# Two-layer hybrid SSD and gated-linear-attention network with modulated RMS normalization

A Trainium2 kernel in Tile, and a series of changes to it. Each change is traced through the code, then its result is given.

The kernel runs two layers over 512 feature-major tokens held in `hT`; each layer normalizes and modulates into `u`, runs two `ssd_in`/`ssd_scan` groups and four `gla_head` heads, projects the results back with `out_part`, and ends with a squared-ReLU feed-forward. TensorE multiplies hi/lo split `F32R` operands into four "acc" banks, while transposes and scan products use four "sp" banks. VectorE and ScalarE evacuate these banks into `hT` and into SBUF tiles such as those of the per-layer pool `mp`, whose tags "t", "bc", "s", "A" and "cv" have fixed slot counts. Most weights arrive by DMA through `wp`, three slots per tag, and pending `ada` blocks that fill `mods` are interleaved between weight blocks. Tile generates the semaphores, and a tile whose tag is full waits for an earlier tile's last reader.

## The inputs

The reference program's inputs, by name, type and shape:

~~~text
x: float32 [1, 256, 1024]
c: float32 [1, 1024]
ctx: float32 [1, 256, 1024]
c_ctx: float32 [1024]
w_ada: float32 [2, 1024, 6144]
b_ada: float32 [2, 6144]
norm1_g: float32 [2, 1024]
w_in: float32 [2, 1024, 5696]
conv_w: float32 [2, 3, 3, 1536]
conv_b: float32 [2, 1536]
dt_bias: float32 [2, 2, 16]
a_log: float32 [2, 2, 16]
d_skip: float32 [2, 2, 16]
ssd_norm_g: float32 [2, 1024]
gla_w2: float32 [2, 2, 16, 512]
gla_b2: float32 [2, 2, 512]
gla_norm_g: float32 [2, 256]
w_out: float32 [2, 2048, 1024]
norm2_g: float32 [2, 1024]
w_ff1: float32 [2, 1024, 4096]
w_ff2: float32 [2, 4096, 1024]
final_norm_g: float32 [1024]
~~~

## The kernel

This version passes the check below.

~~~python
from contextlib import ExitStack
import concourse.bass as bass
import concourse.tile as tile
from concourse import mybir
from concourse.masks import make_identity
from concourse._compat import with_exitstack
F32 = mybir.dt.float32
BF16 = mybir.dt.bfloat16
F32R = mybir.dt.float32r
I32 = mybir.dt.int32
AF = mybir.ActivationFunctionType
ALU = mybir.AluOpType
PSUM = bass.MemoryType.PSUM
P = 128
D = 1024
KD = D // P
T = 512
EPS = 1e-6
C_Z, C_X, C_B, C_C, C_DT, C_Q, C_K, C_V, C_R, C_GA = (
    0, 1024, 2048, 2304, 2560, 2592, 3104, 3616, 4640, 5664)
@with_exitstack
def hybrid_kernel(ctx, tc, x, c, ctx_in, c_ctx, w_ada, b_ada, norm1_g, w_in, conv_w, conv_b,
                  dt_bias, a_log, d_skip, ssd_norm_g, gla_w2, gla_b2, gla_norm_g, w_out,
                  norm2_g, w_ff1, w_ff2, final_norm_g, out):
    nc = tc.nc
    V, S, G, PE = nc.vector, nc.scalar, nc.gpsimd, nc.tensor
    cp = ctx.enter_context(tc.tile_pool(name="cp", bufs=1))
    wp = ctx.enter_context(tc.tile_pool(name="wp", bufs=3))
    acc = ctx.enter_context(tc.tile_pool(name="acc", bufs=4, space=PSUM))
    spp = ctx.enter_context(tc.tile_pool(name="spp", bufs=4, space=PSUM))
    AHEAD = 700
    uid = [0]
    pool = [None]
    def nm(s):
        uid[0] += 1
        return f"{s}{uid[0]}"
    def spt():
        return spp.tile([P, 512], F32, tag="sp", name=nm("sp"))
    def act_(o, i, f, **kw):
        return S.activation(o, i, f, **kw)
    ident = cp.tile([P, P], F32, name="ident")
    make_identity(nc, ident)
    ones = cp.tile([P, 1], F32, name="ones")
    V.memset(ones, 1.0)
    mle_i = cp.tile([P, P], I32, name="mle_i")
    mge_i = cp.tile([P, P], I32, name="mge_i")
    mle = cp.tile([P, P], F32, name="mle")
    mge = cp.tile([P, P], F32, name="mge")
    for t_, sgn in ((mle_i, 1), (mle, 1), (mge_i, -1), (mge, -1)):
        G.memset(t_, 1)
        G.affine_select(t_, t_, pattern=[[sgn, P]], compare_op=ALU.is_ge, fill=0.0, base=0,
                        channel_multiplier=-sgn)
    m128 = cp.tile([P, 513], BF16, name="m128")
    m64 = cp.tile([P, 513], BF16, name="m64")
    for t_, s_ in ((m128, 128), (m64, 64)):
        V.memset(t_, 1.0)
        V.memset(t_[:, 0:513:s_], 0.0)
    sel = cp.tile([P, 48], F32R, name="sel")
    V.tensor_tensor(sel, ident[:, 0:48], ident[:, 64:112], op=ALU.add)
    comb = cp.tile([P, 2], F32, name="comb")
    V.tensor_tensor(comb, ident[:, 0:2], ident[:, 32:34], op=ALU.add)
    V.tensor_tensor(comb, comb, ident[:, 64:66], op=ALU.add)
    V.tensor_tensor(comb, comb, ident[:, 96:98], op=ALU.add)
    hT = cp.tile([P, KD, T], F32, name="hT")
    mods = [cp.tile([P, 48, 2], F32, name=f"mod{l}") for l in range(2)]
    gc1 = [cp.tile([P, KD, 2], F32, name=f"gc1_{l}") for l in range(2)]
    gc2 = [cp.tile([P, KD, 2], F32, name=f"gc2_{l}") for l in range(2)]
    cs = cp.tile([P, KD, 32], F32, name="cs")
    dtb = [cp.tile([48, 1], F32, name=f"dtb{l}") for l in range(2)]
    acol = [cp.tile([48, 1], F32, name=f"acol{l}") for l in range(2)]
    dsk = [cp.tile([P, 16], F32, name=f"dsk{l}") for l in range(2)]
    pA = cp.tile([P, P], F32, name="pA")
    pB = [cp.tile([P, 108], F32, name=f"pB{l}") for l in range(2)]
    pD = cp.tile([P, 84], F32, name="pD")
    with tc.tile_pool(name="st", bufs=1) as st:
        rD = st.tile([84, P], F32, name="rD")
        ld = S.dma_start
        ld(rD[0:8], c.rearrange("a (f p) -> (a f) p", p=P))
        ld(rD[8:16], c_ctx.rearrange("(f p) -> f p", p=P))
        ld(rD[16:40], conv_b.rearrange("l (f p) -> (l f) p", p=P))
        ld(rD[40:56], ssd_norm_g.rearrange("l (f p) -> (l f) p", p=P))
        ld(rD[56:72], gla_b2.rearrange("l d (f p) -> (l d f) p", p=P))
        ld(rD[72:80], final_norm_g.rearrange("(f p) -> f p", p=P))
        ld(rD[80:84], gla_norm_g.rearrange("l (f p) -> (l f) p", p=P))
        xr = []
        for i in range(4):
            xt = st.tile([P, D], F32, name=f"xr{i}")
            src = ctx_in[0] if i < 2 else x[0]
            ld(xt, src[(i % 2) * P:(i % 2 + 1) * P, :])
            xr.append(xt)
        rA = st.tile([P, P], F32, name="rA")
        ld(rA[0:96], b_ada.rearrange("l (f p) -> (l f) p", p=P))
        ld(rA[96:112], norm1_g.rearrange("l (f p) -> (l f) p", p=P))
        ld(rA[112:128], norm2_g.rearrange("l (f p) -> (l f) p", p=P))
        rB = [st.tile([108, P], F32, name=f"rB{l}") for l in range(2)]
        for l in range(2):
            ld(rB[l], conv_w[l].rearrange("a b (f p) -> (a b f) p", p=P))
        dr = st.tile([P, 2, 2, 16], F32, name="dr")
        ld(dr, d_skip.unsqueeze(0).to_broadcast([P, 2, 2, 16]))
        for l in range(2):
            V.tensor_tensor(dsk[l], dr[:, l, 0, :], dr[:, l, 1, :], op=ALU.add)
            V.memset(dtb[l], 0.0)
            V.memset(acol[l], 0.0)
            for d in range(2):
                ld(dtb[l][32 * d:32 * d + 16], dt_bias[l, d].unsqueeze(1))
                ld(acol[l][32 * d:32 * d + 16], a_log[l, d].unsqueeze(1))
            act_(acol[l], acol[l], AF.Exp)
            V.tensor_scalar_mul(acol[l], acol[l], -1.0)
        def cols(dst, rows, n):
            ps = spt()
            PE.transpose(ps[:, 0:n], rows[0:n], ident[0:n, 0:n])
            V.tensor_copy(dst, ps[:, 0:n])
        cols(pD, rD, 84)
        V.memset(cs, 0.0)
        act_(cs[:, :, 0], pD[:, 0:8], AF.Silu)
        act_(cs[:, :, 1], pD[:, 8:16], AF.Silu)
        cols(pA, rA, P)
        for l in range(2):
            cols(pB[l], rB[l], 108)
        for f in range(KD):
            ps = spt()
            for i in range(4):
                PE.transpose(ps[:, i * P:(i + 1) * P], xr[i][:, f * P:(f + 1) * P], ident)
            V.tensor_copy(hT[:, f, :], ps)
    def bada(l, f):
        return pA[:, l * 48 + f:l * 48 + f + 1]
    cb_col = lambda l, f: pD[:, 16 + l * 12 + f:17 + l * 12 + f]
    sn_col = lambda l, f: pD[:, 40 + l * 8 + f:41 + l * 8 + f]
    b2_col = lambda l, d, h: pD[:, 56 + (l * 2 + d) * 4 + h:57 + (l * 2 + d) * 4 + h]
    fin_col = lambda f: pD[:, 72 + f:73 + f]
    gn_col = lambda l, f: pD[:, 80 + l * 2 + f:81 + l * 2 + f]
    cw_col = lambda l, ky, kx, f: pB[l][:, (ky * 3 + kx) * 12 + f:(ky * 3 + kx) * 12 + f + 1]
    def wraw(src, nk, ncol):
        raw = wp.tile([P, nk, ncol], F32, tag="wraw", name=nm("wr"))
        nc.sync.dma_start(raw, src.rearrange("(k p) c -> p k c", p=P))
        return raw
    def wsplit(raw, nk, ncol):
        hi = wp.tile([P, nk, ncol], F32R, tag="whi", name=nm("wh"))
        lo = wp.tile([P, nk, ncol], F32R, tag="wlo", name=nm("wl"))
        act_(hi, raw, AF.Copy)
        V.tensor_tensor(lo, raw, hi.bitcast(F32), op=ALU.subtract)
        return hi, lo
    fill = []
    nblk = [0]
    def filler():
        if fill and nblk[0] >= 4:
            nblk[0] = 0
            ada(*fill.pop(0))
    def wblock(src, nk, ncol):
        nblk[0] += 1
        with tc.high_priority(offset=AHEAD):
            return wsplit(wraw(src, nk, ncol), nk, ncol)
    def mm3(ps, a, b, start, stop):
        PE.matmul(ps, lhsT=a[0], rhs=b[0], start=start, stop=False)
        PE.matmul(ps, lhsT=a[0], rhs=b[1], start=False, stop=False)
        PE.matmul(ps, lhsT=a[1], rhs=b[0], start=False, stop=stop)
    def ada(l, blocks, rb=2):
        for b in blocks:
            ps = acc.tile([P, 512], F32, tag="acc", name=nm("acc"))
            for half in range(8 // rb):
                src = w_ada[l, half * rb * P:(half + 1) * rb * P, b * 512:b * 512 + 512]
                if rb == 2:
                    raw = wraw(src, rb, 512)
                else:
                    raw = pool[0].tile([P, rb, 512], F32, tag="wada", name=nm("wa"))
                    nc.sync.dma_start(raw, src.rearrange("(k p) c -> p k c", p=P))
                for kk in range(rb):
                    k = half * rb + kk
                    j = k % 4
                    PE.matmul(ps[32 * j:32 * j + 32, :], lhsT=cs[:, k, :], rhs=raw[:, kk, :],
                              start=k < 4, stop=k >= 4, tile_position=(0, 32 * j))
            part = cp.tile([P, 512], F32, tag="part", name=nm("ada"))
            act_(part, ps, AF.Copy)
            p2 = acc.tile([P, 512], F32, tag="acc", name=nm("acc"))
            for i in range(4):
                PE.matmul(p2[:, 2 * i:2 * i + 2], lhsT=part[:, i * P:(i + 1) * P], rhs=comb,
                          start=True, stop=True)
            V.tensor_tensor(mods[l][:, b * 4:b * 4 + 4, :],
                            p2[:, 0:8].rearrange("p (a b) -> p a b", b=2),
                            pA[:, l * 48 + b * 4:l * 48 + b * 4 + 4].unsqueeze(2).to_broadcast([P, 4, 2]),
                            op=ALU.add)
    def gains(l, which):
        gc = (gc1, gc2)[which][l]
        s0 = 8 + 24 * which
        g0 = 96 + 16 * which + 8 * l
        V.scalar_tensor_tensor(gc, mods[l][:, s0:s0 + 8, :], 1.0,
                               pA[:, g0:g0 + 8].unsqueeze(2).to_broadcast([P, KD, 2]),
                               op0=ALU.add, op1=ALU.mult)
        return gc
    def rsqrt(src, n, mean, eps=EPS):
        v = cp.tile([P, n], F32, tag=f"rsv{n}", name=nm("rsv"), bufs=3)
        y = cp.tile([P, n], F32, tag=f"rsy{n}", name=nm("rsy"), bufs=3)
        t_ = cp.tile([P, n], F32, tag=f"rst{n}", name=nm("rst"), bufs=3)
        V.tensor_scalar(v, src, mean, eps, op0=ALU.mult, op1=ALU.add)
        act_(t_, v, AF.Ln)
        act_(y, t_, AF.Exp, scale=-0.5)
        V.tensor_tensor(t_, y, y, op=ALU.mult)
        V.tensor_tensor(t_, t_, v, op=ALU.mult)
        V.tensor_scalar(t_, t_, -0.5, 1.5, op0=ALU.mult, op1=ALU.add)
        V.tensor_tensor(y, y, t_, op=ALU.mult)
        return y
    def rms_stats(t0):
        n = (T - t0) // P
        ss = spt()
        for f in range(KD):
            sq = pool[0].tile([P, T], F32, tag="t", name=nm("sq"))
            act_(sq[:, t0:T], hT[:, f, t0:T], AF.Square)
            for i in range(n):
                PE.matmul(ss[:, i:i + 1], lhsT=sq[:, t0 + i * P:t0 + (i + 1) * P], rhs=ones,
                          start=f == 0 and i == 0, stop=f == KD - 1 and i == n - 1)
        return rsqrt(ss[:, 0:n], n, 1.0 / D)
    def segs(t0):
        return [(0, 256, 1), (256, 512, 0)] if t0 == 0 else [(256, 512, 0)]
    def norm_u(l, which, t0):
        y = rms_stats(t0)
        n = (T - t0) // P
        gc = gains(l, which)
        bc = spt()
        for i in range(n):
            PE.matmul(bc[:, t0 + i * P:t0 + (i + 1) * P], lhsT=y[:, i:i + 1].to_broadcast([P, P]),
                      rhs=ident, start=True, stop=True)
        u = []
        for f in range(KD):
            uh = pool[0].tile([P, T], F32R, tag="t", name=nm("uh"))
            ul = pool[0].tile([P, T], F32R, tag="t", name=nm("ul"))
            t_ = pool[0].tile([P, T], F32, tag="t", name=nm("nt"))
            V.tensor_tensor(t_[:, t0:T], hT[:, f, t0:T], bc[:, t0:T], op=ALU.mult)
            for a, b, v in segs(t0):
                V.tensor_scalar(t_[:, a:b], t_[:, a:b], gc[:, f, v:v + 1],
                                mods[l][:, 24 * which + f, v:v + 1], op0=ALU.mult, op1=ALU.add)
            act_(uh[:, t0:T], t_[:, t0:T], AF.Copy)
            V.tensor_tensor(ul[:, t0:T], t_[:, t0:T], uh[:, t0:T].bitcast(F32), op=ALU.subtract)
            u.append((uh, ul))
        return u
    def usl(u, k, a, b):
        return (u[k][0][:, a:b], u[k][1][:, a:b])
    def wsl(w, k, a, b):
        return (w[0][:, k, a:b], w[1][:, k, a:b])
    def proj_fm(w, u, c0, n, t0, evac, nk=KD):
        ncol = 256 if n % 256 == 0 else 128
        bk = 1024 // ncol
        for b in range(n // ncol):
            filler()
            cc = c0 + b * ncol
            ws = [wblock(w[i * bk * P:(i + 1) * bk * P, cc:cc + ncol], bk, ncol) for i in range(nk // bk)]
            for f in range(ncol // P):
                ps = acc.tile([P, T], F32, tag="acc", name=nm("acc"))
                for k in range(nk):
                    mm3(ps[:, t0:T], wsl(ws[k // bk], k % bk, f * P, (f + 1) * P), usl(u, k, t0, T),
                        k == 0, k == nk - 1)
                with tc.high_priority(offset=AHEAD):
                    evac(b * (ncol // P) + f, ps)
    def proj_fk(w, u, c0, t0, evac, f0=0):
        pss = [acc.tile([P, T], F32, tag="acc", name=nm("acc")) for _ in range(4)]
        for b in range(4):
            wb = wblock(w[b * 2 * P:(b + 1) * 2 * P, c0:c0 + 512], 2, 512)
            for kk in range(2):
                k = b * 2 + kk
                for f in range(4):
                    mm3(pss[f][:, t0:T], wsl(wb, kk, f * P, (f + 1) * P), usl(u, k, t0, T), k == 0, k == KD - 1)
        for f in range(4):
            with tc.high_priority(offset=AHEAD):
                evac(f0 + f, pss[f])
    def proj_tm(w, u, c0, t0, evac):
        filler()
        tl = list(range(t0 // P, 4))
        pss = {i: acc.tile([P, T], F32, tag="acc", name=nm("acc")) for i in tl}
        for b in range(4):
            wb = wblock(w[b * 2 * P:(b + 1) * 2 * P, c0:c0 + 512], 2, 512)
            for i in tl:
                for kk in range(2):
                    k = b * 2 + kk
                    mm3(pss[i], usl(u, k, i * P, (i + 1) * P), wsl(wb, kk, 0, 512), k == 0, k == KD - 1)
        for i in tl:
            with tc.high_priority(offset=AHEAD):
                evac(i, pss[i])
    def small(l, u):
        wv = w_in[l].rearrange("(k p) c -> p k c", p=P)
        w2 = mp.tile([112, 512], F32, tag="w2", name=nm("w2"), bufs=1)
        ps = acc.tile([P, T], F32, tag="acc", name=nm("acc"))
        for b in range(2):
            raw = wp.tile([P, 4, 112], F32, tag="wraw", name=nm("wr"))
            G.memset(raw, 0.0)
            for d in range(2):
                ks = slice(4 * b, 4 * b + 4)
                nc.sync.dma_start(raw[:, :, 32 * d:32 * d + 16], wv[:, ks, C_DT + 16 * d:C_DT + 16 * d + 16])
                nc.sync.dma_start(raw[:, :, 64 + 32 * d:80 + 32 * d], wv[:, ks, C_GA + 16 * d:C_GA + 16 * d + 16])
            hi, lo = wsplit(raw, 4, 112)
            for kk in range(4):
                k = 4 * b + kk
                mm3(ps[0:112], (hi[:, kk, :], lo[:, kk, :]), usl(u, k, 0, T), k == 0, k == KD - 1)
        for d in range(2):
            nc.sync.dma_start(w2[64 + 32 * d:80 + 32 * d, :], gla_w2[l, d])
        ga = mp.tile([112, T], F32, tag="ga", name=nm("ga"), bufs=1)
        act_(ga[64:112], ps[64:112], AF.Copy)
        sA = mp.tile([112, T], F32, tag="t", name=nm("sA"))
        sB = mp.tile([112, T], F32, tag="t", name=nm("sB"))
        t1 = mp.tile([48, T], F32, tag="t", name=nm("t1"))
        t2 = mp.tile([48, T], F32, tag="t", name=nm("t2"))
        ahl = mp.tile([112, T], F32R, tag="ahl", name=nm("ahl"), bufs=1)
        V.memset(sA[32:64], 0.0)
        V.memset(sB[32:64], 0.0)
        act_(t1, ps[0:48], AF.Identity, bias=dtb[l][:, 0:1])
        act_(t2, ps[0:48], AF.Abs, bias=dtb[l][:, 0:1])
        act_(t2, t2, AF.Exp, scale=-1.0)
        act_(t2, t2, AF.Ln, bias=1.0)
        V.scalar_tensor_tensor(t1, t1, 0.0, t2, op0=ALU.max, op1=ALU.add)
        act_(sA[64:112], t1, AF.Copy)
        V.tensor_scalar(t2, t1, acol[l][:, 0:1], None, op0=ALU.mult)
        V.tensor_tensor_scan(sA[0:32], m128[0:32, 0:T], t2[0:32], 0.0, op0=ALU.mult, op1=ALU.add)
        V.tensor_tensor_scan(sA[32:48][:, ::-1], m128[32:48, 1:T + 1][:, ::-1], t2[32:48][:, ::-1], 0.0,
                             op0=ALU.mult, op1=ALU.add)
        V.tensor_copy(ahl, m128[0:112, 0:T])
        act_(ahl[0:48], sA[0:48], AF.Copy)
        V.tensor_tensor(ahl[64:112], sA[0:48], ahl[0:48].bitcast(F32), op=ALU.subtract)
        act_(sB[0:48], sA[0:48], AF.Exp)
        a3 = sA.rearrange("p (i t) -> p i t", t=P)
        t3 = t2.rearrange("p (i t) -> p i t", t=P)
        V.tensor_tensor(t3[0:32], a3[0:32, :, P - 1:P].to_broadcast([32, 4, P]), a3[0:32], op=ALU.subtract)
        V.tensor_tensor(t3[32:48], a3[32:48, :, 0:1].to_broadcast([16, 4, P]), a3[32:48], op=ALU.subtract)
        act_(t2, t2, AF.Exp)
        V.tensor_tensor(sB[64:112], t2, t1, op=ALU.mult)
        tms = []
        for s_ in (sA, sB):
            pt = spt()
            for i in range(4):
                PE.transpose(pt[:, i * 112:i * 112 + 112], s_[:, i * P:(i + 1) * P], ident[0:112, 0:112])
            tm = mp.tile([P, 4, 112], F32, tag=f"tm{len(tms)}", name=nm("tm"), bufs=1)
            act_(tm, pt[:, 0:448].rearrange("p (i r) -> p i r", r=112), AF.Copy)
            tms.append(tm)
        naf = mp.tile([P, 4, 16], F32, tag="naf", name=nm("naf"), bufs=1)
        V.tensor_scalar_mul(naf, tms[0][:, :, 0:16], -1.0)
        decs = []
        for d in range(2):
            pd = spt()
            row = P - 1 if d == 0 else 0
            for i in range(4):
                PE.matmul(pd[:, i * 16:i * 16 + 16], lhsT=ident[:, row:row + 1].to_broadcast([P, P]),
                          rhs=tms[1][:, i, 32 * d:32 * d + 16], start=True, stop=True)
            dec = mp.tile([P, 4, 16], F32, tag=f"dec{d}", name=nm("dec"), bufs=1)
            V.tensor_copy(dec, pd[:, 0:64].rearrange("p (i r) -> p i r", r=16))
            decs.append(dec)
        return dict(ga=ga, w2=w2, ahl=ahl, tm1=tms[0], naf=naf, tm2=tms[1], dec=decs)
    def mt(n="t"):
        return mp.tile([P, T], F32, tag="t", name=nm(n))
    def bt_(n="b"):
        return mp.tile([P, T], F32, tag="bc", bufs=7, name=nm(n))
    def sc(n="s"):
        return mp.tile([P, T], F32, tag="s", bufs=NS, name=nm(n))
    def conv(l, f, ps, t0, dst):
        a = mp.tile([P, T], F32, tag="cv", bufs=NC, name=nm("cv"))
        act_(a[:, t0:T], ps[:, t0:T], AF.Identity, bias=cb_col(l, f), scale=cw_col(l, 1, 1, f))
        if t0 == 0:
            for kx, o0, i0 in ((0, 1, 0), (2, 0, 1)):
                V.scalar_tensor_tensor(a[:, o0:o0 + 255], ps[:, i0:i0 + 255], cw_col(l, 1, kx, f),
                                       a[:, o0:o0 + 255], op0=ALU.mult, op1=ALU.add)
        a3 = a[:, 256:512].rearrange("p (y x) -> p y x", x=64)
        p3 = ps[:, 256:512].rearrange("p (y x) -> p y x", x=64)
        for ky in range(3):
            for kx in range(3):
                if ky == 1 and kx == 1:
                    continue
                y0, y1 = max(0, 1 - ky), min(4, 5 - ky)
                x0, x1 = max(0, 1 - kx), min(64, 65 - kx)
                V.scalar_tensor_tensor(a3[:, y0:y1, x0:x1],
                                       p3[:, y0 + ky - 1:y1 + ky - 1, x0 + kx - 1:x1 + kx - 1],
                                       cw_col(l, ky, kx, f), a3[:, y0:y1, x0:x1],
                                       op0=ALU.mult, op1=ALU.add)
        dst = a if dst is None else dst
        act_(dst[:, t0:T], a[:, t0:T], AF.Silu)
        return dst
    def bcast(ap, n):
        return ap.unsqueeze(2).to_broadcast([ap.shape[0], ap.shape[1], n])
    def to_tok(src, dst):
        ps = spt()
        for i in range(4):
            PE.transpose(ps[:, i * P:(i + 1) * P], src[:, i * P:(i + 1) * P], ident)
        act_(dst, ps.rearrange("p (i c) -> p i c", c=P), AF.Copy)
    def to_heads(slabs, tl, gcol):
        t0 = tl[0] * P
        ps = spt()
        for i in tl:
            PE.transpose(ps[:, i * P:(i + 1) * P], slabs(i), ident)
        hh = mp.tile([P, T], F32R, tag="t", name=nm("hh"))
        hl = mp.tile([P, T], F32R, tag="t", name=nm("hl"))
        act_(hh[:, t0:T], ps[:, t0:T], AF.Copy, scale=gcol)
        V.scalar_tensor_tensor(hl[:, t0:T], ps[:, t0:T], gcol, hh[:, t0:T].bitcast(F32),
                               op0=ALU.mult, op1=ALU.subtract)
        return hh, hl
    def ssd_in(l, g, u, t0, after=None):
        r = {}
        xt = mp.tile([P, 4, 512], F32, tag="A", bufs=NA, name=nm("xt"))
        r["x"] = xt
        def evX(f, ps):
            sx = conv(l, g * 4 + f, ps, 0, None)
            to_tok(sx, xt[:, :, f * P:(f + 1) * P])
        if after is not None:
            proj_fk(w_in[l], u, C_X + g * 512, 0, evX)
            r["sm"] = after()
        else:
            proj_fm(w_in[l], u, C_X + g * 512, 512, 0, evX)
        r["B"] = bt_("BT")
        r["C"] = bt_("CT")
        bt = bt_("Bt").rearrange("p (i c) -> p i c", c=P)
        r["Bt"] = bt
        def evB(f, ps):
            conv(l, 8 + g, ps, 0, r["B"])
            to_tok(r["B"], bt)
        proj_fm(w_in[l], u, C_B + g * P, P, 0, evB)
        proj_fm(w_in[l], u, C_C + g * P, P, t0, lambda f, ps: conv(l, 10 + g, ps, t0, r["C"]))
        zt = mp.tile([P, 4, 512], F32, tag="A", bufs=NA, name=nm("zt"))
        r["z"] = zt
        proj_tm(w_in[l], u, C_Z + g * 512, t0, lambda i, ps: act_(zt[:, i, :], ps, AF.Silu))
        return r
    def ssd_scan(l, g, r, sm, t0):
        tl = list(range(t0 // P, 4))
        n = len(tl)
        BT, CT, Bt, xt, zt = r["B"], r["C"], r["Bt"], r["x"], r["z"]
        tm1, tm2, dec, ahl, naf = sm["tm1"], sm["tm2"], sm["dec"], sm["ahl"], sm["naf"]
        x4 = xt.rearrange("p i (h q) -> p i h q", q=64)
        y = mp.tile([P, 4, 512], F32, tag="A", bufs=NA, name=nm("y"))
        H = {}
        for d, order in ((0, (0, 1, 2, 3)), (1, (1, 0, 3, 2))):
            prev = None
            hst = mp.tile([P, 3, 512], F32, tag="A", bufs=NA, name=nm("H"))
            for idx, i in enumerate(order):
                H[d, i] = prev
                if idx == 3:
                    break
                xw = sc("xw")
                V.tensor_tensor(xw.rearrange("p (h q) -> p h q", q=64), x4[:, i],
                                bcast(tm2[:, i, 64 + 32 * d + 8 * g:72 + 32 * d + 8 * g], 64), op=ALU.mult)
                ps = spt()
                PE.matmul(ps, lhsT=Bt[:, i, :], rhs=xw, start=True, stop=True)
                nh = hst[:, idx]
                if prev is None:
                    act_(nh, ps, AF.Copy)
                else:
                    V.tensor_tensor(nh.rearrange("p (h q) -> p h q", q=64),
                                    prev.rearrange("p (h q) -> p h q", q=64),
                                    bcast(dec[d][:, i, 8 * g:8 * g + 8], 64), op=ALU.mult)
                    V.tensor_tensor(nh, nh, ps, op=ALU.add)
                prev = nh
        for hh in range(8):
            act_(y[:, tl[0]:4, hh * 64:hh * 64 + 64], xt[:, tl[0]:4, hh * 64:hh * 64 + 64], AF.Copy,
                 scale=dsk[l][:, g * 8 + hh:g * 8 + hh + 1])
        for i in tl:
            for d in range(2):
                if H[d, i] is None:
                    continue
                ps = spt()
                PE.matmul(ps, lhsT=CT[:, i * P:(i + 1) * P], rhs=H[d, i], start=True, stop=True)
                e = bcast(tm2[:, i, 32 * d + 8 * g:32 * d + 8 * g + 8], 64)
                t_ = sc("yo")
                V.tensor_tensor(t_.rearrange("p (h q) -> p h q", q=64),
                                ps.rearrange("p (h q) -> p h q", q=64), e, op=ALU.mult)
                V.tensor_tensor(y[:, i], y[:, i], t_, op=ALU.add)
        pc = spt()
        for i in tl:
            PE.matmul(pc[:, i * P:(i + 1) * P], lhsT=BT[:, i * P:(i + 1) * P], rhs=CT[:, i * P:(i + 1) * P],
                      start=True, stop=True)
        cbf, cbb = sc("cbf"), sc("cbb")
        def v3(t_):
            return t_[:, t0:T].rearrange("p (i t) -> p i t", t=P)
        for dst, m in ((cbf, mle), (cbb, mge)):
            V.tensor_tensor(v3(dst), v3(pc), m.unsqueeze(1).to_broadcast([P, n, P]), op=ALU.mult)
        for hp in range(4):
            py = spt()
            for hh in range(2):
                hg = g * 8 + hp * 2 + hh
                gm = sc("gm")
                w = sc("w")
                for d in range(2):
                    pa = spt()
                    rr = 32 * d + hg
                    PE.matmul(pa[:, t0:T], lhsT=sel[0:112, rr:rr + 1].to_broadcast([112, P]),
                              rhs=ahl[:, t0:T], start=True, stop=True)
                    if d == 0:
                        for i in tl:
                            sl = slice(i * P, (i + 1) * P)
                            act_(gm[:, sl], pa[:, sl], AF.Identity, bias=naf[:, i, hg:hg + 1])
                    else:
                        for i in tl:
                            sl = slice(i * P, (i + 1) * P)
                            V.scalar_tensor_tensor(gm[:, sl], pa[:, sl], tm1[:, i, rr:rr + 1], gm[:, sl],
                                                   op0=ALU.subtract, op1=ALU.min)
                act_(gm[:, t0:T], gm[:, t0:T], AF.Exp)
                for i in tl:
                    sl = slice(i * P, (i + 1) * P)
                    act_(w[:, sl], cbf[:, sl], AF.Copy, scale=tm1[:, i, 64 + hg:65 + hg])
                    V.scalar_tensor_tensor(w[:, sl], cbb[:, sl], tm1[:, i, 96 + hg:97 + hg], w[:, sl],
                                           op0=ALU.mult, op1=ALU.add)
                V.tensor_tensor(w[:, t0:T], w[:, t0:T], gm[:, t0:T], op=ALU.mult)
                for i in tl:
                    PE.matmul(py[:, i * P + hh * 64:i * P + hh * 64 + 64], lhsT=w[:, i * P:(i + 1) * P],
                              rhs=xt[:, i, hp * P + hh * 64:hp * P + hh * 64 + 64], start=True, stop=True)
            yv = y[:, tl[0]:4, hp * P:(hp + 1) * P]
            V.tensor_tensor(yv, v3(py), yv, op=ALU.add)
        ss = cp.tile([P, 4], F32, tag="ss", name=nm("ss"), bufs=2)
        for i in tl:
            V.tensor_tensor(y[:, i], y[:, i], zt[:, i], op=ALU.mult)
            act_(sc("sq"), y[:, i], AF.Square, accum_out=ss[:, i:i + 1])
        rs = rsqrt(ss[:, tl[0]:4], n, 1.0 / 512)
        for i in tl:
            V.tensor_scalar(y[:, i], y[:, i], rs[:, i - tl[0]:i - tl[0] + 1], None, op0=ALU.mult)
        return [to_heads(lambda i: y[:, i, f * P:(f + 1) * P], tl, sn_col(l, g * 4 + f)) for f in range(4)]
    def gla_in(l, p, u, t0):
        r = {"q": [], "k": []}
        def ev(key, t0_):
            def f_(f, ps):
                t_ = bt_(key)
                act_(t_[:, t0_:T], ps[:, t0_:T], AF.Copy)
                r[key].append(t_)
            return f_
        proj_fm(w_in[l], u, C_K + p * 256, 256, 0, ev("k", 0))
        proj_fm(w_in[l], u, C_Q + p * 256, 256, t0, ev("q", t0))
        vt = mp.tile([P, 4, 512], F32, tag="A", bufs=NA, name=nm("vt"))
        rt = mp.tile([P, 4, 512], F32, tag="A", bufs=NA, name=nm("rt"))
        proj_tm(w_in[l], u, C_V + p * 512, 0, lambda i, ps: act_(vt[:, i, :], ps, AF.Copy))
        proj_tm(w_in[l], u, C_R + p * 512, t0, lambda i, ps: act_(rt[:, i, :], ps, AF.Silu))
        r["v"], r["r"] = vt, rt
        return r
    def gla_head(l, h, r, sm, t0):
        hh = h % 2
        tl = list(range(t0 // P, 4))
        n = len(tl)
        i0 = tl[0]
        q, k, vt, rt = r["q"][hh], r["k"][hh], r["v"], r["r"]
        vsl = lambda i: vt[:, i, hh * 256:hh * 256 + 256]
        ql, kl, dc = [], [], []
        def v4(t_):
            return t_.rearrange("p (i s t) -> p i s t", s=2, t=64)
        for d in range(2):
            pg = spt()
            PE.matmul(pg, lhsT=sm["w2"][64 + 32 * d:80 + 32 * d, h * P:(h + 1) * P],
                      rhs=sm["ga"][64 + 32 * d:80 + 32 * d, :], start=True, stop=True)
            t1, t2 = sc("g1"), sc("g2")
            b2 = b2_col(l, d, h)
            V.tensor_scalar(t1, pg, b2, 0.0, op0=ALU.add, op1=ALU.min)
            act_(t2, pg, AF.Abs, bias=b2)
            act_(t2, t2, AF.Exp, scale=-1.0)
            act_(t2, t2, AF.Ln, bias=1.0)
            V.tensor_tensor(t1, t1, t2, op=ALU.subtract)
            if d == 0:
                V.tensor_tensor_scan(t2, m64[:, 0:T], t1, 0.0, op0=ALU.mult, op1=ALU.add)
            else:
                V.tensor_tensor_scan(t2[:, ::-1], m64[:, 1:T + 1][:, ::-1], t1[:, ::-1], 0.0,
                                     op0=ALU.mult, op1=ALU.add)
            act_(t1, t2, AF.Exp, scale=1.0 / 16)
            act_(t2, t2, AF.Exp, scale=-1.0 / 16)
            dd = mp.tile([P, 4, 2], F32, tag="dd", name=nm("dd"), bufs=4)
            e4 = v4(t1)
            V.tensor_copy(dd, e4[:, :, :, 63 if d == 0 else 0])
            qk = mp.tile([P, 2, 4, 3, 64], F32, tag="A", bufs=NA, name=nm("qk"))
            qq, kk = qk[:, 0], qk[:, 1]
            for s in range(2):
                V.scalar_tensor_tensor(qq[:, i0:4, 2 * s, :], v4(q)[:, i0:4, s], float(P) ** -0.5,
                                       e4[:, i0:4, s], op0=ALU.mult, op1=ALU.mult)
            V.tensor_tensor(kk[:, :, 0:3:2, :], v4(k), v4(t2), op=ALU.mult)
            first, second = (0, 1) if d == 0 else (1, 0)
            V.tensor_tensor(qq[:, i0:4, 1, :], qq[:, i0:4, 2 * second, :],
                            bcast(dd[:, i0:4, first], 64), op=ALU.mult)
            V.tensor_tensor(kk[:, :, 1, :], kk[:, :, 2 * first, :], bcast(dd[:, :, first], 64), op=ALU.mult)
            ql.append(qq.rearrange("p i s t -> p i (s t)"))
            kl.append(kk.rearrange("p i s t -> p i (s t)"))
            dc.append(dd)
        St = {}
        sst = mp.tile([P, 2, 3, 256], F32, tag="A", bufs=NA, name=nm("St"))
        for d, order in ((0, (0, 1, 2, 3)), (1, (1, 0, 3, 2))):
            ko = 64 if d == 0 else 0
            pk = spt()
            km = sc("km")
            o3 = order[:3]
            for i in o3:
                PE.transpose(pk[:, i * P:(i + 1) * P], kl[d][:, i, ko:ko + P], ident)
            lo_, hi_ = min(o3) * P, (max(o3) + 1) * P
            if d == 0:
                act_(km[:, lo_:hi_], pk[:, lo_:hi_], AF.Copy)
            else:
                act_(km[:, 0:256], pk[:, 0:256], AF.Copy)
                act_(km[:, 384:512], pk[:, 384:512], AF.Copy)
            prev = None
            first, second = (0, 1) if d == 0 else (1, 0)
            for idx, i in enumerate(order):
                St[d, i] = prev
                if idx == 3:
                    break
                ps = spt()
                PE.matmul(ps[:, 0:256], lhsT=km[:, i * P:(i + 1) * P], rhs=vsl(i), start=True, stop=True)
                ns = sst[:, d, idx]
                d1 = dc[d][:, i, first:first + 1]
                d2 = dc[d][:, i, second:second + 1]
                if prev is None:
                    act_(ns, ps[:, 0:256], AF.Copy, scale=d2)
                else:
                    V.scalar_tensor_tensor(ns, prev, d1, ps[:, 0:256], op0=ALU.mult, op1=ALU.add)
                    V.tensor_scalar(ns, ns, d2, None, op0=ALU.mult)
                prev = ns
        att = []
        for d in range(2):
            pa = spt()
            for i in tl:
                for s in range(2):
                    PE.matmul(pa[64 * s:64 * s + 64, i * P:(i + 1) * P], lhsT=kl[d][:, i, 128 * s:128 * s + 64],
                              rhs=ql[d][:, i, 64 * s:64 * s + P], start=True, stop=True,
                              tile_position=(0, 64 * s))
            at = sc("at")
            G.memset(at, 0.0)
            m = mle_i if d == 0 else mge_i
            V.copy_predicated(at[:, t0:T].rearrange("p (i t) -> p i t", t=P),
                              m.unsqueeze(1).to_broadcast([P, n, P]),
                              pa[:, t0:T].rearrange("p (i t) -> p i t", t=P))
            att.append(at)
        V.tensor_tensor(att[0][:, t0:T], att[0][:, t0:T], att[1][:, t0:T], op=ALU.add)
        ss = cp.tile([P, 4], F32, tag="ss", name=nm("ss"), bufs=2)
        pos, ozs = {}, {}
        for i in tl:
            if i % 2 == 0:
                po = spt()
            p_ = po[:, (i % 2) * 256:(i % 2) * 256 + 256]
            pos[i] = p_
            ops = [(att[0][:, i * P:(i + 1) * P], vsl(i))]
            for d in range(2):
                if St[d, i] is not None:
                    ops.append((ql[d][:, i, 64 * d:64 * d + P], St[d, i]))
            for j, (a, b) in enumerate(ops):
                PE.matmul(p_, lhsT=a, rhs=b, start=j == 0, stop=j == len(ops) - 1)
            if i % 2 == 0:
                oz = sc("oz").rearrange("p (i c) -> p i c", c=256)
            ozs[i] = oz
            act_(oz[:, i % 2], p_, AF.Square, accum_out=ss[:, i:i + 1])
        rs = rsqrt(ss[:, i0:4], n, 1.0 / 256)
        for i in tl:
            V.scalar_tensor_tensor(ozs[i][:, i % 2], pos[i], rs[:, i - i0:i - i0 + 1], rt[:, i, hh * 256:hh * 256 + 256],
                                   op0=ALU.mult, op1=ALU.mult)
        return [to_heads(lambda i: ozs[i][:, i % 2, f * P:(f + 1) * P], tl, gn_col(l, f)) for f in range(2)]
    def add_res(l, which, t0):
        def ev(f, ps):
            for a, b, v in segs(t0):
                V.scalar_tensor_tensor(hT[:, f, a:b], ps[:, a:b], mods[l][:, 16 + 24 * which + f, v:v + 1],
                                       hT[:, f, a:b], op0=ALU.mult, op1=ALU.add)
        return ev
    def out_part(l, row0, hd, t0):
        proj_fm(w_out[l, row0:row0 + 512], hd, 0, D, t0, add_res(l, 0, t0), nk=4)
    def ff(l, u, t0):
        for qt in range(4):
            hid = []
            def ev(f, ps):
                hh = fp.tile([P, T], F32R, tag="t", name=nm("fh"))
                hl = fp.tile([P, T], F32R, tag="t", name=nm("fl"))
                t_ = fp.tile([P, T], F32, tag="t", name=nm("ft"))
                act_(t_[:, t0:T], ps[:, t0:T], AF.Relu)
                act_(hh[:, t0:T], t_[:, t0:T], AF.Square)
                V.tensor_tensor(t_[:, t0:T], t_[:, t0:T], t_[:, t0:T], op=ALU.mult)
                V.tensor_tensor(hl[:, t0:T], t_[:, t0:T], hh[:, t0:T].bitcast(F32), op=ALU.subtract)
                hid.append((hh, hl))
            if qt == 0:
                proj_fk(w_ff1[l], u, 0, t0, ev)
                proj_fm(w_ff1[l], u, 512, 512, t0, ev)
            else:
                proj_fm(w_ff1[l], u, qt * 1024, 1024, t0, ev)
            proj_fm(w_ff2[l, qt * 1024:(qt + 1) * 1024], hid, 0, D, t0, add_res(l, 1, t0))
    NA, NT, NS, NC = 6, 25, 8, 3
    with tc.tile_pool(name="sa", bufs=6, reuse_waits="tile") as sa:
        pool[0] = sa
        ada(0, range(0, 4), 4)
    for l in range(2):
        t0 = 0 if l == 0 else 256
        with tc.tile_pool(name=f"mp{l}", bufs=NT, reuse_waits="tile") as mp:
            pool[0] = mp
            if l == 0:
                fill += [(0, (b,)) for b in range(4, 12)]
            u = norm_u(l, 0, 0)
            s0 = ssd_in(l, 0, u, t0, lambda: small(l, u))
            sm = s0["sm"]
            hs0 = ssd_scan(l, 0, s0, sm, t0)
            s1 = ssd_in(l, 1, u, t0)
            hs1 = ssd_scan(l, 1, s1, sm, t0)
            out_part(l, 0, hs0, t0)
            g0 = gla_in(l, 0, u, t0)
            hg0 = gla_head(l, 0, g0, sm, t0) + gla_head(l, 1, g0, sm, t0)
            g1 = gla_in(l, 1, u, t0)
            hg1 = gla_head(l, 2, g1, sm, t0) + gla_head(l, 3, g1, sm, t0)
            out_part(l, 512, hs1, t0)
            out_part(l, 1024, hg0, t0)
            out_part(l, 1536, hg1, t0)
            while fill:
                ada(*fill.pop(0))
        with tc.tile_pool(name=f"fp{l}", bufs=56, reuse_waits="tile") as fp:
            pool[0] = fp
            if l == 0:
                fill += [(1, (b,)) for b in range(12)]
            u = norm_u(l, 1, t0)
            ff(l, u, t0)
            while fill:
                ada(*fill.pop(0))
    with tc.tile_pool(name="op", bufs=4, reuse_waits="tile") as op:
        pool[0] = op
        pts = []
        for i in range(2):
            for b in range(2):
                pts.append((i, b, acc.tile([P, T], F32, tag="acc", name=nm("acc"))))
        for f in range(KD):
            V.tensor_scalar(hT[:, f, 0:256], hT[:, f, 256:T], fin_col(f), None, op0=ALU.mult)
            for i, b, ps in pts:
                if f // 4 == b:
                    PE.transpose(ps[:, f % 4 * P:f % 4 * P + P], hT[:, f, i * P:(i + 1) * P], ident)
        y = rms_stats(256)
        for i, b, ps in pts:
            ot = op.tile([P, 512], F32, tag="ot", name=nm("ot"))
            if b == 0:
                V.tensor_scalar(ot, ps, y[:, i:i + 1], None, op0=ALU.mult)
            else:
                act_(ot, ps, AF.Copy, scale=y[:, i:i + 1])
            nc.sync.dma_start(out[0, i * P:(i + 1) * P, b * 512:(b + 1) * 512], ot)
_INS = ['x', 'c', 'ctx', 'c_ctx', 'w_ada', 'b_ada', 'norm1_g', 'w_in', 'conv_w', 'conv_b', 'dt_bias', 'a_log',
        'd_skip', 'ssd_norm_g', 'gla_w2', 'gla_b2', 'gla_norm_g', 'w_out', 'norm2_g', 'w_ff1', 'w_ff2',
        'final_norm_g']
_OUTS = [((1, 256, 1024), 'float32')]
def kernel(**inputs):
    import numpy as _np
    import concourse.bacc as _bacc
    import concourse.tile as _tile
    from concourse import mybir as _mybir
    from concourse.bass_utils import run_bass_kernel_spmd as _run
    nc = _bacc.Bacc("TRN2", target_bir_lowering=False, num_devices=1)
    arrays, args = {}, []
    for name in _INS:
        a = _np.ascontiguousarray(inputs[name])
        arrays[f"in_{name}_dram"] = a
        args.append(nc.dram_tensor(f"in_{name}_dram", a.shape, _mybir.dt.from_np(a.dtype), kind="ExternalInput").ap())
    for i, (shape, dtype) in enumerate(_OUTS):
        dt = _mybir.dt.from_np(_np.dtype(dtype))
        args.append(nc.dram_tensor(f"out_{i}_dram", shape, dt, kind="ExternalOutput").ap())
    with _tile.TileContext(nc) as tc:
        hybrid_kernel(tc, *args)
    r = _run(nc, [arrays], core_ids=[0])
    got = tuple(r.results[0][f"out_{i}_dram"] for i in range(len(_OUTS)))
    return got[0]
~~~

## The check

Each version is built for the chip and then run in the instruction-level simulator with its race detector on. The run must end, and the outputs must be finite and agree with the reference within bounds. A version can fail by a data race (a PSUM bank conflict among them), a semaphore race, a deadlock, NaN or inf, wrong values, a read of memory that it has not written, or a refusal by the build. The simulator fills memory that was never written with NaN and refuses most reads of bytes that still belong to an earlier tile. Tile gives a tile its slot at its first write; tiles of one tag take their slots in the order in which the code first writes them, while other ready work may be reordered; a deadlock over slots is found when the kernel is built.

## Change 1, to the kernel above

~~~diff
--- before.py
+++ after.py
@@ -142,12 +142,10 @@
         return hi, lo
     fill = []
     nblk = [0]
-    def filler():
-        if fill and nblk[0] >= 4:
-            nblk[0] = 0
-            ada(*fill.pop(0))
     def wblock(src, nk, ncol):
         nblk[0] += 1
+        if fill and nblk[0] % 4 == 0:
+            ada(*fill.pop(0))
         with tc.high_priority(offset=AHEAD):
             return wsplit(wraw(src, nk, ncol), nk, ncol)
     def mm3(ps, a, b, start, stop):
@@ -156,7 +154,7 @@
         PE.matmul(ps, lhsT=a[1], rhs=b[0], start=False, stop=stop)
     def ada(l, blocks, rb=2):
         for b in blocks:
-            ps = acc.tile([P, 512], F32, tag="acc", name=nm("acc"))
+            ps = spt()
             for half in range(8 // rb):
                 src = w_ada[l, half * rb * P:(half + 1) * rb * P, b * 512:b * 512 + 512]
                 if rb == 2:
@@ -171,7 +169,7 @@
                               start=k < 4, stop=k >= 4, tile_position=(0, 32 * j))
             part = cp.tile([P, 512], F32, tag="part", name=nm("ada"))
             act_(part, ps, AF.Copy)
-            p2 = acc.tile([P, 512], F32, tag="acc", name=nm("acc"))
+            p2 = spt()
             for i in range(4):
                 PE.matmul(p2[:, 2 * i:2 * i + 2], lhsT=part[:, i * P:(i + 1) * P], rhs=comb,
                           start=True, stop=True)
@@ -240,7 +238,6 @@
         ncol = 256 if n % 256 == 0 else 128
         bk = 1024 // ncol
         for b in range(n // ncol):
-            filler()
             cc = c0 + b * ncol
             ws = [wblock(w[i * bk * P:(i + 1) * bk * P, cc:cc + ncol], bk, ncol) for i in range(nk // bk)]
             for f in range(ncol // P):
@@ -262,7 +259,6 @@
             with tc.high_priority(offset=AHEAD):
                 evac(f0 + f, pss[f])
     def proj_tm(w, u, c0, t0, evac):
-        filler()
         tl = list(range(t0 // P, 4))
         pss = {i: acc.tile([P, T], F32, tag="acc", name=nm("acc")) for i in tl}
         for b in range(4):
~~~

The change drops `filler`, has `wblock` emit one pending `ada` block at every fourth call, and moves `ada`'s `ps` and `p2` from the `acc` pool to `spt()`. Two things are to be checked: whether the four "sp" slots always free up for `ada`'s tiles and the evacuation transposes, and whether `mods[0]` columns 16–23 are written before `add_res` reads them.

`u` keeps 8 pairs, 16 of the 25 "t" slots, until the last `gla_in`, and `hs0` keeps 8. The second `ssd_scan` ends in four `to_heads` calls, each with `ps = spt()`. Their transposes fill all four "sp" slots; the first `hh` takes "t" slot 25, the first `hl` waits, and each `ps` stays held for an unwritten `hl`. Only `hs0` can return a "t" slot.

`wblock` runs 10 times per `ssd_in`, so call 24 is the fourth column block of `out_part` on `hs0`, and `nblk[0] % 4 == 0` puts an `ada` block in front of its weights. That `ada`'s `ps` needs a fifth "sp" slot. Three of its four raw tiles fill "wraw", and the `w_out` block queues behind the fourth. So `hs0`'s last matmuls lack weights, "t" stays full and the four `ps` tiles stay held: a closed circle.

Columns 16–23 are blocks 4 and 5, emitted at calls 4 and 8, before `out_part`; that place holds. The build ends in a deadlock.

Verdict: it deadlocks.

Result: the version deadlocked.

~~~text
DeadlockException: Deadlock detected!
Tile wr431_2409 (needed by I-2410, InstDMACopy from kernel.py::135) is waiting for a slot of tag 'wraw' of pool 'wp' (bufs=3); all of that tag's slots are held by wr428_2397, wr429_2401, wr430_2405.
Tile hl402_2258 (needed by I-2260, InstTensorScalarPtr from kernel.py::383) is waiting for a slot of tag 't' of pool 'mp0' (bufs=25); all of that tag's slots are held by hh238_1376, hh241_1385, hh244_1394, hh247_1403, hh401_2257, hl239_1377, hl242_1386, hl245_1395, hl248_1404, uh46_383, uh49_391, uh52_399, uh55_407, uh58_415, uh61_423, uh64_431, uh67_439, ul47_384, ul50_392, ul53_400, ul56_408, ul59_416, ul62_424, ul65_432, ul68_440.
[cut]
~~~

## Change 2, to the kernel above

~~~diff
--- before.py
+++ after.py
@@ -399,9 +399,9 @@
             r["sm"] = after()
         else:
             proj_fm(w_in[l], u, C_X + g * 512, 512, 0, evX)
-        r["B"] = bt_("BT")
-        r["C"] = bt_("CT")
-        bt = bt_("Bt").rearrange("p (i c) -> p i c", c=P)
+        r["B"] = mt("BT")
+        r["C"] = mt("CT")
+        bt = mt("Bt").rearrange("p (i c) -> p i c", c=P)
         r["Bt"] = bt
         def evB(f, ps):
             conv(l, 8 + g, ps, 0, r["B"])
@@ -508,7 +508,7 @@
         r = {"q": [], "k": []}
         def ev(key, t0_):
             def f_(f, ps):
-                t_ = bt_(key)
+                t_ = mt(key)
                 act_(t_[:, t0_:T], ps[:, t0_:T], AF.Copy)
                 r[key].append(t_)
             return f_
~~~

The change allocates `BT`, `CT`, `Bt` and the `q` and `k` tiles with `mt`, under tag "t" with its 25 slots, instead of `bt_`. Two things are to be checked: whether the second `ssd_in` finds "t" slots while `u` and `hs0` are held, and whether `gla_in`'s evacuations find "t" slots without waiting on a later `out_part`.

`u` holds 16 "t" slots and `hs0` 8. In the second `ssd_in`, `BT` takes slot 25; `Bt` and `CT` wait. `conv` has already read its PSUM tile into a "cv" tile, so no "acc" slot is held. `out_part` on `hs0` needs weights, "acc" tiles and `mods`, so it runs and returns 8 slots. This place holds.

`hs1` then brings "t" to 24, and the first `gla_in` writes its first `k` into slot 25. The second `k` and both `q` evacuations wait, each holding an "acc" slot: three of four. The V `proj_tm` needs four accumulators at once, since every weight block feeds all four. It gets one, and its blocks fill the three "whi" slots.

A "t" slot could come from `u`, which this projection still reads; from the first `k`, read into `qk`, an "A" tile first written after `vt`, which this projection fills; or from `hs1`, whose `out_part` writes its "acc" tiles later. Each waits on the stuck evacuation, so the build deadlocks.

Verdict: it deadlocks.

Result: the version deadlocked.

~~~text
DeadlockException: Deadlock detected!
Tile k441_2496 (needed by I-2497, InstActivation from kernel.py::40) is waiting for a slot of tag 't' of pool 'mp0' (bufs=25); all of that tag's slots are held by hh387_2207, hh390_2216, hh393_2225, hh396_2234, hl388_2208, hl391_2217, hl394_2226, hl397_2235, k439_2469, uh46_383, uh49_391, uh52_399, uh55_407, uh58_415, uh61_423, uh64_431, uh67_439, ul47_384, ul50_392, ul53_400, ul56_408, ul59_416, ul62_424, ul65_432, ul68_440.
Tile acc462_2592 (needed by I-2607, InstMatmult from kernel.py::154) is waiting for a slot of tag 'acc' of pool 'acc' (bufs=4); all of that tag's slots are held by acc440_2471, acc448_2510, acc450_2537, acc461_2591.
[cut]
~~~

## Change 3, to the kernel above

~~~diff
--- before.py
+++ after.py
@@ -142,12 +142,10 @@
         return hi, lo
     fill = []
     nblk = [0]
-    def filler():
-        if fill and nblk[0] >= 4:
-            nblk[0] = 0
-            ada(*fill.pop(0))
     def wblock(src, nk, ncol):
         nblk[0] += 1
+        if fill and nblk[0] % 4 == 0:
+            ada(*fill.pop(0))
         with tc.high_priority(offset=AHEAD):
             return wsplit(wraw(src, nk, ncol), nk, ncol)
     def mm3(ps, a, b, start, stop):
@@ -156,7 +154,7 @@
         PE.matmul(ps, lhsT=a[1], rhs=b[0], start=False, stop=stop)
     def ada(l, blocks, rb=2):
         for b in blocks:
-            ps = acc.tile([P, 512], F32, tag="acc", name=nm("acc"))
+            ps = spt()
             for half in range(8 // rb):
                 src = w_ada[l, half * rb * P:(half + 1) * rb * P, b * 512:b * 512 + 512]
                 if rb == 2:
@@ -171,7 +169,7 @@
                               start=k < 4, stop=k >= 4, tile_position=(0, 32 * j))
             part = cp.tile([P, 512], F32, tag="part", name=nm("ada"))
             act_(part, ps, AF.Copy)
-            p2 = acc.tile([P, 512], F32, tag="acc", name=nm("acc"))
+            p2 = spt()
             for i in range(4):
                 PE.matmul(p2[:, 2 * i:2 * i + 2], lhsT=part[:, i * P:(i + 1) * P], rhs=comb,
                           start=True, stop=True)
@@ -240,7 +238,6 @@
         ncol = 256 if n % 256 == 0 else 128
         bk = 1024 // ncol
         for b in range(n // ncol):
-            filler()
             cc = c0 + b * ncol
             ws = [wblock(w[i * bk * P:(i + 1) * bk * P, cc:cc + ncol], bk, ncol) for i in range(nk // bk)]
             for f in range(ncol // P):
@@ -262,7 +259,6 @@
             with tc.high_priority(offset=AHEAD):
                 evac(f0 + f, pss[f])
     def proj_tm(w, u, c0, t0, evac):
-        filler()
         tl = list(range(t0 // P, 4))
         pss = {i: acc.tile([P, T], F32, tag="acc", name=nm("acc")) for i in tl}
         for b in range(4):
@@ -343,8 +339,6 @@
         return dict(ga=ga, w2=w2, ahl=ahl, tm1=tms[0], naf=naf, tm2=tms[1], dec=decs)
     def mt(n="t"):
         return mp.tile([P, T], F32, tag="t", name=nm(n))
-    def bt_(n="b"):
-        return mp.tile([P, T], F32, tag="bc", bufs=7, name=nm(n))
     def sc(n="s"):
         return mp.tile([P, T], F32, tag="s", bufs=NS, name=nm(n))
     def conv(l, f, ps, t0, dst):
@@ -399,9 +393,9 @@
             r["sm"] = after()
         else:
             proj_fm(w_in[l], u, C_X + g * 512, 512, 0, evX)
-        r["B"] = bt_("BT")
-        r["C"] = bt_("CT")
-        bt = bt_("Bt").rearrange("p (i c) -> p i c", c=P)
+        r["B"] = mt("BT")
+        r["C"] = mt("CT")
+        bt = mt("Bt").rearrange("p (i c) -> p i c", c=P)
         r["Bt"] = bt
         def evB(f, ps):
             conv(l, 8 + g, ps, 0, r["B"])
@@ -508,7 +502,7 @@
         r = {"q": [], "k": []}
         def ev(key, t0_):
             def f_(f, ps):
-                t_ = bt_(key)
+                t_ = mt(key)
                 act_(t_[:, t0_:T], ps[:, t0_:T], AF.Copy)
                 r[key].append(t_)
             return f_
@@ -660,7 +654,7 @@
             else:
                 proj_fm(w_ff1[l], u, qt * 1024, 1024, t0, ev)
             proj_fm(w_ff2[l, qt * 1024:(qt + 1) * 1024], hid, 0, D, t0, add_res(l, 1, t0))
-    NA, NT, NS, NC = 6, 25, 8, 3
+    NA, NT, NS, NC = 6, 32, 8, 3
     with tc.tile_pool(name="sa", bufs=6, reuse_waits="tile") as sa:
         pool[0] = sa
         ada(0, range(0, 4), 4)
~~~

The change calls `ada` from `wblock` with its PSUM tiles from `spt()`, removes `bt_` in favour of `mt`, and raises `NT` to 32. Two things are to be checked: whether the second `gla_in` finds "t" slots for `k` and `q` while `u`, `hs1` and `hg0` are held, and whether the four "sp" slots serve `ada` beside the other `spt()` users.

At the second `gla_in`, `u` holds 16 "t" slots, `hs1` 8 and `hg0` 8, which is all 32. `hs1` and `hg0` are read only by `out_part` calls written after this `gla_in`, and `u` is read by its V and R projections. The first new `k` therefore needs a thirty-third slot. The K projection fills two "acc" tiles and the Q projection two more. Their evacuations wait in "t" order, so all four "acc" slots stay held.

V's `proj_tm` cannot write its first accumulator, so `u` keeps its slots. The `out_part` on `hs1` writes its "acc" tiles after V's, so `hs1` and `hg0` keep theirs. `k` waits for "t", "t" for V or `out_part`, and both for the "acc" tile that `k` holds.

The eight pending `ada` blocks leave at `wblock` calls 4 to 32, the last inside the first `gla_in`. `hs1` fitted in 32 slots, so its `to_heads` tiles drained, and "sp" serves each `ada`. The first place alone deadlocks the build.

Verdict: it deadlocks.

Result: the version deadlocked.

~~~text
DeadlockException: Deadlock detected!
Tile wh621_3431 (needed by I-3433, InstActivation from kernel.py::40) is waiting for a slot of tag 'whi' of pool 'wp' (bufs=3); all of that tag's slots are held by wh612_3341, wh615_3371, wh618_3401.
Tile acc607_3335 (needed by I-3345, InstMatmult from kernel.py::152) is waiting for a slot of tag 'acc' of pool 'acc' (bufs=4); all of that tag's slots are held by acc591_3213, acc593_3240, acc601_3279, acc603_3306.
Tile wr633_3527 (needed by I-3528, InstDMACopy from kernel.py::135) is waiting for a slot of tag 'wraw' of pool 'wp' (bufs=3); all of that tag's slots are held by wr620_3429, wr627_3467, wr630_3497.
[cut]
~~~

## Change 4, to the kernel above

~~~diff
--- before.py
+++ after.py
@@ -660,7 +660,7 @@
             else:
                 proj_fm(w_ff1[l], u, qt * 1024, 1024, t0, ev)
             proj_fm(w_ff2[l, qt * 1024:(qt + 1) * 1024], hid, 0, D, t0, add_res(l, 1, t0))
-    NA, NT, NS, NC = 6, 25, 8, 3
+    NA, NT, NS, NC = 6, 32, 9, 3
     with tc.tile_pool(name="sa", bufs=6, reuse_waits="tile") as sa:
         pool[0] = sa
         ada(0, range(0, 4), 4)
@@ -676,8 +676,8 @@
             hs0 = ssd_scan(l, 0, s0, sm, t0)
             s1 = ssd_in(l, 1, u, t0)
             hs1 = ssd_scan(l, 1, s1, sm, t0)
+            g0 = gla_in(l, 0, u, t0)
             out_part(l, 0, hs0, t0)
-            g0 = gla_in(l, 0, u, t0)
             hg0 = gla_head(l, 0, g0, sm, t0) + gla_head(l, 1, g0, sm, t0)
             g1 = gla_in(l, 1, u, t0)
             hg1 = gla_head(l, 2, g1, sm, t0) + gla_head(l, 3, g1, sm, t0)
~~~

The change raises `NT` to 32 and `NS` to 9, and emits the first `gla_in` before `out_part` consumes `hs0`. Two things are to be checked: whether the pools `cp`, `wp` and `mp` together fit in an SBUF partition, and whether the "t" and "bc" slots cover `u`, `hs0`, `hs1` and `g0`'s `q` and `k` until `out_part` releases `hs0`.

Per partition, `mp` asks for "t" 32 × 2 KiB = 64, "bc" 7 × 2 = 14, "s" 9 × 2 = 18, "A" 6 × 8 = 48 and "cv" 3 × 2 = 6. `w2`, `ga` and `ahl` add 6, the two `tm` tiles 3.5, and `naf`, the two `dec` tiles and four `dd` slots 0.875. The sum is 160.375 KiB.

The Trainium skill, on its page "SBUF — State Buffer", leaves about 208 KiB usable per partition. `wp` holds `wraw`, `whi` and `wlo` at three slots of 4 KiB, 36 in all. `hT` in `cp` is 8 × 512 × 4 bytes, 16 KiB. That leaves 156 KiB even before the masks, `ident`, `part` and `mods` are counted, so the layer-0 pool cannot be placed.

For the slots themselves, `u`, `hs0` and `hs1` need 16 + 8 + 8 = 32 of "t", and `g0`'s four tiles beside `BT`, `CT` and `Bt` need 7 of "bc". Both counts fit, but a pool without room gives no addresses: the build refuses the kernel.

Verdict: the build refuses it.

Result: the version was refused by the build.

~~~text
ValueError: Not enough space for pool "mp0" with 160.375 kb per partition, max_allocated=0 in MemoryType.SB. There was 144.4375 kb per partition left
  Pool allocated at kernel.py:669
  line 736, in kernel: hybrid_kernel(tc, *args)
~~~

## Change 5, to the kernel above

~~~diff
--- before.py
+++ after.py
@@ -660,7 +660,7 @@
             else:
                 proj_fm(w_ff1[l], u, qt * 1024, 1024, t0, ev)
             proj_fm(w_ff2[l, qt * 1024:(qt + 1) * 1024], hid, 0, D, t0, add_res(l, 1, t0))
-    NA, NT, NS, NC = 6, 25, 8, 3
+    NA, NT, NS, NC = 6, 32, 8, 3
     with tc.tile_pool(name="sa", bufs=6, reuse_waits="tile") as sa:
         pool[0] = sa
         ada(0, range(0, 4), 4)
@@ -676,8 +676,8 @@
             hs0 = ssd_scan(l, 0, s0, sm, t0)
             s1 = ssd_in(l, 1, u, t0)
             hs1 = ssd_scan(l, 1, s1, sm, t0)
+            g0 = gla_in(l, 0, u, t0)
             out_part(l, 0, hs0, t0)
-            g0 = gla_in(l, 0, u, t0)
             hg0 = gla_head(l, 0, g0, sm, t0) + gla_head(l, 1, g0, sm, t0)
             g1 = gla_in(l, 1, u, t0)
             hg1 = gla_head(l, 2, g1, sm, t0) + gla_head(l, 3, g1, sm, t0)
~~~

The change raises `NT` to 32, leaves `NS` at 8, and emits the first `gla_in` ahead of the `out_part` that consumes `hs0`. Two things are to be checked: whether `g0`'s `q` and `k` tiles find "bc" slots without waiting on that `out_part`, and whether `mp`'s tags fit in the SBUF space left beside `cp` and `wp`.

Tag "bc" has 7 slots. The first scan's `BT`, `CT` and `Bt` are gone once it ends, the second `ssd_in` takes three, and `gla_in` writes two `k` and two `q`: seven in all. The second scan's three have their last readers inside `ssd_scan`, and `hs1` fits under "t" as 16 + 8 + 8 = 32. No "bc" tile waits on `out_part`, so this place holds.

In KiB per partition, `mp` sums to 64 for "t", 14 for "bc", 16 for "s", 48 for "A" and 6 for "cv". `w2`, `ga` and `ahl` take 6, the `tm` tiles 3.5, and `naf`, `dec` and `dd` 0.875. The total is 158.375.

The Trainium skill's page "SBUF — State Buffer" puts the usable partition at about 208 KiB. Three `wp` tags of three 4 KiB slots take 36, and `hT` takes 16 of `cp`. The 156 left are further reduced by `ident`, the masks, `part`, `pA`, `pB` and `mods`. `mp0` exceeds the space, and the build refuses it.

Verdict: the build refuses it.

Result: the version was refused by the build.

~~~text
ValueError: Not enough space for pool "mp0" with 158.375 kb per partition, max_allocated=0 in MemoryType.SB. There was 144.4375 kb per partition left
  Pool allocated at kernel.py:669
  line 736, in kernel: hybrid_kernel(tc, *args)
~~~

## Change 6, to the kernel above

~~~diff
--- before.py
+++ after.py
@@ -142,12 +142,10 @@
         return hi, lo
     fill = []
     nblk = [0]
-    def filler():
-        if fill and nblk[0] >= 4:
-            nblk[0] = 0
-            ada(*fill.pop(0))
     def wblock(src, nk, ncol):
         nblk[0] += 1
+        if fill and nblk[0] % 4 == 0:
+            ada(*fill.pop(0))
         with tc.high_priority(offset=AHEAD):
             return wsplit(wraw(src, nk, ncol), nk, ncol)
     def mm3(ps, a, b, start, stop):
@@ -156,7 +154,7 @@
         PE.matmul(ps, lhsT=a[1], rhs=b[0], start=False, stop=stop)
     def ada(l, blocks, rb=2):
         for b in blocks:
-            ps = acc.tile([P, 512], F32, tag="acc", name=nm("acc"))
+            ps = spt()
             for half in range(8 // rb):
                 src = w_ada[l, half * rb * P:(half + 1) * rb * P, b * 512:b * 512 + 512]
                 if rb == 2:
@@ -171,7 +169,7 @@
                               start=k < 4, stop=k >= 4, tile_position=(0, 32 * j))
             part = cp.tile([P, 512], F32, tag="part", name=nm("ada"))
             act_(part, ps, AF.Copy)
-            p2 = acc.tile([P, 512], F32, tag="acc", name=nm("acc"))
+            p2 = spt()
             for i in range(4):
                 PE.matmul(p2[:, 2 * i:2 * i + 2], lhsT=part[:, i * P:(i + 1) * P], rhs=comb,
                           start=True, stop=True)
@@ -240,7 +238,6 @@
         ncol = 256 if n % 256 == 0 else 128
         bk = 1024 // ncol
         for b in range(n // ncol):
-            filler()
             cc = c0 + b * ncol
             ws = [wblock(w[i * bk * P:(i + 1) * bk * P, cc:cc + ncol], bk, ncol) for i in range(nk // bk)]
             for f in range(ncol // P):
@@ -262,7 +259,6 @@
             with tc.high_priority(offset=AHEAD):
                 evac(f0 + f, pss[f])
     def proj_tm(w, u, c0, t0, evac):
-        filler()
         tl = list(range(t0 // P, 4))
         pss = {i: acc.tile([P, T], F32, tag="acc", name=nm("acc")) for i in tl}
         for b in range(4):
@@ -399,9 +395,9 @@
             r["sm"] = after()
         else:
             proj_fm(w_in[l], u, C_X + g * 512, 512, 0, evX)
-        r["B"] = bt_("BT")
-        r["C"] = bt_("CT")
-        bt = bt_("Bt").rearrange("p (i c) -> p i c", c=P)
+        r["B"] = mt("BT")
+        r["C"] = mt("CT")
+        bt = mt("Bt").rearrange("p (i c) -> p i c", c=P)
         r["Bt"] = bt
         def evB(f, ps):
             conv(l, 8 + g, ps, 0, r["B"])
@@ -508,7 +504,7 @@
         r = {"q": [], "k": []}
         def ev(key, t0_):
             def f_(f, ps):
-                t_ = bt_(key)
+                t_ = mt(key)
                 act_(t_[:, t0_:T], ps[:, t0_:T], AF.Copy)
                 r[key].append(t_)
             return f_
@@ -660,7 +656,7 @@
             else:
                 proj_fm(w_ff1[l], u, qt * 1024, 1024, t0, ev)
             proj_fm(w_ff2[l, qt * 1024:(qt + 1) * 1024], hid, 0, D, t0, add_res(l, 1, t0))
-    NA, NT, NS, NC = 6, 25, 8, 3
+    NA, NT, NS, NC = 6, 32, 8, 3
     with tc.tile_pool(name="sa", bufs=6, reuse_waits="tile") as sa:
         pool[0] = sa
         ada(0, range(0, 4), 4)
@@ -676,8 +672,8 @@
             hs0 = ssd_scan(l, 0, s0, sm, t0)
             s1 = ssd_in(l, 1, u, t0)
             hs1 = ssd_scan(l, 1, s1, sm, t0)
+            g0 = gla_in(l, 0, u, t0)
             out_part(l, 0, hs0, t0)
-            g0 = gla_in(l, 0, u, t0)
             hg0 = gla_head(l, 0, g0, sm, t0) + gla_head(l, 1, g0, sm, t0)
             g1 = gla_in(l, 1, u, t0)
             hg1 = gla_head(l, 2, g1, sm, t0) + gla_head(l, 3, g1, sm, t0)
~~~

The change calls `ada` from `wblock` using `spt()`, puts the former `bt_` tiles under "t" with `NT` at 32, and emits the first `gla_in` before `hs0`'s `out_part`. Two things are to be checked: whether `g0`'s `k` and `q` find "t" slots while `u`, `hs0` and `hs1` are held, and whether `ada`'s tiles always find a free "sp" slot.

Before `gla_in` writes anything, "t" carries `u` with 16 slots, `hs0` with 8 and `hs1` with 8: all 32. `BT`, `CT` and `Bt` are no longer live, since their last readers precede the `y` that `to_heads` transposes. The first `k` needs one slot more. The only reader of `hs0` is `out_part(l, 0, hs0, t0)`, now written after `gla_in`.

The K projection leaves two unevacuated "acc" tiles and Q two more, which is all four slots. V's `proj_tm` waits for its first accumulator, and `out_part`'s accumulators are first written after those of V and R. Without V, `u` stays; without `out_part`, `hs0` stays. Both wait for "acc", "acc" waits for the `k` evacuation, and that waits for "t": the circle closes.

`ada` runs at `wblock` call 24 in the Q projection and call 28 in V. All eight `hs1` tiles had slots, so their `to_heads` tiles drained, and `ada`'s `ps` and `p2` empty into `part` and `mods`. "sp" holds; the build deadlocks over "t" and "acc".

Verdict: it deadlocks.

Result: the version deadlocked.

~~~text
DeadlockException: Deadlock detected!
Tile k419_2325 (needed by I-2326, InstActivation from kernel.py::40) is waiting for a slot of tag 't' of pool 'mp0' (bufs=32); all of that tag's slots are held by hh238_1376, hh241_1385, hh244_1394, hh247_1403, hh401_2257, hh404_2266, hh407_2275, hh410_2284, hl239_1377, hl242_1386, hl245_1395, hl248_1404, hl402_2258, hl405_2267, hl408_2276, hl411_2285, uh46_383, uh49_391, uh52_399, uh55_407, uh58_415, uh61_423, uh64_431, uh67_439, ul47_384, ul50_392, ul53_400, ul56_408, ul59_416, ul62_424, ul65_432, ul68_440.
Tile acc441_2447 (needed by I-2457, InstMatmult from kernel.py::152) is waiting for a slot of tag 'acc' of pool 'acc' (bufs=4); all of that tag's slots are held by acc418_2300, acc420_2327, acc435_2391, acc437_2418.
[cut]
~~~

## Change 7, to the kernel above

~~~diff
--- before.py
+++ after.py
@@ -399,9 +399,9 @@
             r["sm"] = after()
         else:
             proj_fm(w_in[l], u, C_X + g * 512, 512, 0, evX)
-        r["B"] = bt_("BT")
-        r["C"] = bt_("CT")
-        bt = bt_("Bt").rearrange("p (i c) -> p i c", c=P)
+        r["B"] = mt("BT")
+        r["C"] = mt("CT")
+        bt = mt("Bt").rearrange("p (i c) -> p i c", c=P)
         r["Bt"] = bt
         def evB(f, ps):
             conv(l, 8 + g, ps, 0, r["B"])
~~~

The change allocates `BT`, `CT` and `Bt` in `ssd_in` with `mt`, under the 25-slot tag "t", while `gla_in` keeps `bt_` and tag "bc". Two things are to be checked: whether the second `ssd_in` can get three "t" slots beside `u` and `hs0`, and whether `out_part` can release `hs0` while the evacuations into `CT` and `Bt` wait.

`u` holds 16 "t" slots and `hs0` 8 when the second `ssd_in` reaches its B projection. First writes come in the order `BT`, `Bt`, `CT`. `BT` takes slot 25; the copy into `Bt` and the Silu into `CT` wait for `hs0`.

While they wait, `to_tok` keeps one "sp" tile and C's `conv` one "cv" tile of three. No "acc" slot is held, because `conv` has read its `ps` into the "cv" tile and Z goes to the "A" tile `zt`. `out_part` on `hs0` and the `ada` block that `filler` emits in it use `wp`, `part`, "acc", `hT` and `mods`; columns 16–23 were filled by blocks 4 and 5 emitted earlier. They need no "t" or "sp" slot, so `out_part` runs through and returns 8 slots.

Then `u`, `BT`, `Bt` and `CT` make 19. The scan's matmuls read these three before `y` is complete, so `hs1` brings "t" to 24. `gla_in`'s four tiles lie in "bc", which has 7 slots.

Verdict: it passes the check.

Result: the version passed the check.
